# A change to a kernel

A Trainium2 kernel in Tile. Each change is traced through the code before it is run; then its result is given, and at the end why.

## The inputs

From the reference program:

~~~python
D_MODEL = 1024
BATCH = 1
SEQ = 256
DEPTH = 2
GRID_W = 64
CTX_LEN = 256
N_MIXERS = 3
N_POOL_LAYERS = len(range(0, DEPTH, N_MIXERS))
N_DIFF_LAYERS = len(range(1, DEPTH, N_MIXERS))
N_NAT_LAYERS = len(range(2, DEPTH, N_MIXERS))
D_FF = ((8 * D_MODEL // 3 + 255) // 256) * 256
N_MOD = 9
POOL_WINDOWS = (2, 4, 8, 16)
POOL_GROUPS = len(POOL_WINDOWS)
POOL_GW = D_MODEL // POOL_GROUPS
DIFF_HEADS = 8
DIFF_HD = D_MODEL // DIFF_HEADS // 2
NAT_HEADS = 16
NAT_HD = D_MODEL // NAT_HEADS
NAT_WIN_ROWS = 8
NAT_WIN_COLS = 16
ROPE_THETA = 10000.0
Q_BLOCK = 128
NORM_EPS = 1e-6
HEAD_DIM = 64
N_A_LAYERS = DEPTH // 2
N_B_LAYERS = DEPTH - N_A_LAYERS
MEM_LEN = 256
MEM_HEADS = 4
MEM_W = MEM_HEADS * HEAD_DIM
RWKV_HEADS = (D_MODEL - MEM_W) // HEAD_DIM
RWKV_W = RWKV_HEADS * HEAD_DIM
DECAY_LORA = 64
AAA_LORA = 64
GATE_LORA = 128
RWKV_SHIFT_W = 3 * RWKV_W + DECAY_LORA + AAA_LORA + GATE_LORA
A_IN_W = RWKV_SHIFT_W + MEM_W
DIL_GROUP_HEADS = 4
BLOCK = 128
def setup_inputs(seed=0):
    out = dict(first_inputs(seed))
    for name, value in second_inputs(seed + 1).items():
        if name != "x":
            out[name + "_2"] = value
    return out
def setup_inputs(seed=0):
    import zlib
    import numpy as np
    out = dict(_drawn_inputs(seed))
    spreads = {}
    factors = {'ffn_pre_norm_2': 4.526,
     'mix_norm_2': 3.098,
     'ffn_post_norm_2': 5.571,
     'mem_norm_2': 8.0,
     'mem_q_norm_2': 8.0,
     'mem_k_norm_2': 8.0,
     'a_w_up_2': 4.593,
     'a_a0_2': 3.288,
     'a_kk_scale_2': 51.008,
     'a_k_a_2': 5.88,
     'a_lnx_g_2': 26.386,
     'a_lnx_b_2': 53.551,
     'b_q_norm_2': 8.0,
     'kv_norm_2': 8.0,
     'kv_k_norm_2': 8.0,
     'rel_bias_2': 12.093}
    for name, (base, spread) in spreads.items():
        noise = np.random.default_rng([zlib.crc32(name.encode()), seed]).standard_normal(out[name].shape)
        drawn = base * np.exp(spread * noise) if base else spread * noise
        out[name] = __import__('jax').numpy.asarray(drawn.astype(out[name].dtype))
    for name, factor in factors.items():
        out[name] = (out[name] * factor).astype(out[name].dtype)
    return out
~~~

## The kernel

This version passes the check below. Parts that the changes do not touch are left out, as marked.

~~~python
import math
from contextlib import ExitStack
import concourse.bass as bass
import concourse.tile as tile
from concourse import mybir
from concourse._compat import with_exitstack
F32 = mybir.dt.float32
F32R = mybir.dt.float32r
I32 = mybir.dt.int32
U8 = mybir.dt.uint8
AF = mybir.ActivationFunctionType
ALU = mybir.AluOpType
AX = mybir.AxisListType
PSUM = bass.MemoryType.PSUM
DRAM = bass.MemoryType.DRAM
D = 1024
NC = 8
T = 256
FF = 2816
HALF = 11
EPS = 1e-6
LNX_EPS = 64e-5
LAM_INIT = 0.8 - 0.6 * math.exp(-0.3)
CONSTS = {1: [("perm", 128), ("cos", 256), ("sin", 256)],
          2: [("blk", 128), ("blk2", 2), ("smask", 256), ("gmask", 128), ("xmask", 128), ("eye", 64), ("hsel", 128)]}
NCONST = {i: sum(w for _, w in c) for i, c in CONSTS.items()}
MAGIC = 0x5F3759DF
class Core:
    def __init__(self, ctx, tc, a):
        self.tc, self.nc, self.a = tc, tc.nc, a
        self.ctx, self.scopes, self.pages, self.banks = ctx, [None] * 3, {}, {}
        self.beside = None
        self.cst = self.pool("cst", 1)
        self.res = self.pool("res", 1)
        self.smp = self.pool("smp", 2)
        self.drp = self.pool("drp", 1, space=DRAM)
        self.rawp, self.whp, self.wlp = self.pool("rawp", 2), self.pool("whp", 3), self.pool("wlp", 3)
        nc = self.nc
        self.ones = self.cst.tile([128, 128], F32, name="ones")
        nc.vector.memset(self.ones, 1.0)
        self.magic = self.cst.tile([128, 1], I32, name="magic")
        nc.vector.memset(self.magic, MAGIC)
    def pool(self, name, bufs, ctx=None, **k):
        return (ctx or self.ctx).enter_context(self.tc.tile_pool(name=name, bufs=bufs, **k))
    def stage(self, name, banks, level=2, **bufs):
        for n in range(2, level - 1, -1):
            if self.scopes[n] is not None:
                self.scopes[n].close()
                self.scopes[n] = None
        sc = self.scopes[level] = ExitStack()
        self.pages.update({r: self.pool(r + name, b, sc) for r, b in bufs.items()})
        self.banks.update({r: (self.pool("m" + r + name, b, sc, space=PSUM), r) for r, b in banks.items()})
    def close(self):
        for n in range(2, -1, -1):
            if self.scopes[n] is not None:
                self.scopes[n].close()
# ... lines 57 to 69 left out
    def load_first(self):
        nc = self.nc
        self.vecs = self.cst.tile([128, NV], F32, name="vecs")
        nc.sync.dma_start(out=self.vecs, in_=self.a["vecs"])
        self.ident = self.cst.tile([128, 128], F32, name="ident")
        nc.sync.dma_start(out=self.ident, in_=self.a["ident"])
    def side(self, **bufs):
        if self.beside is not None:
            self.beside.close()
        self.beside = ExitStack()
        self.pages.update({r: self.pool(r + "side", b, self.beside, side="right") for r, b in bufs.items()})
    def page(self, dt=F32, name="pg", n=512, role=None):
        role = role or ("g" if n > 272 else "hp")
        return self.pages[role].tile([128, n], dt, tag=role, name=name)
    def bank(self, name, role="s", n=512):
        pool, tag = self.banks[role]
        return pool.tile([128, n], F32, tag=tag, name=name)
    def mm(self, name):
        return self.bank(name, "m")
    def ms(self, name):
        return self.bank(name, "s")
    def sm(self, shape, name="sm", tag=None):
        return self.smp.tile(shape, F32, tag=tag or name, name=name)
    def wblk(self, src, n):
        nc = self.nc
        raw = self.rawp.tile([128, 2048], F32, tag="raw", name="raw")
        nc.sync.dma_start(out=raw[:, :n], in_=src)
        hi = self.whp.tile([128, 2048], F32R, tag="hi", name="whi")
        lo = self.wlp.tile([128, 2048], F32R, tag="lo", name="wlo")
        h = n // 2
        for s in (slice(0, h), slice(h, n)):
            nc.scalar.copy(out=hi[:, s], in_=raw[:, s])
            nc.vector.tensor_sub(lo[:, s], raw[:, s], hi[:, s].bitcast(F32))
        return hi, lo
    def mac3(self, out, wh, wl, xh, xl, start, stop):
        mmul = self.nc.tensor.matmul
        mmul(out, lhsT=wh, rhs=xh, start=start, stop=False)
        mmul(out, lhsT=wh, rhs=xl, start=False, stop=False)
        mmul(out, lhsT=wl, rhs=xh, start=False, stop=stop)
    def split(self, hi, lo, x):
        self.nc.scalar.copy(out=hi, in_=x)
        self.nc.vector.tensor_sub(lo, x, hi.bitcast(F32))
    def scaled_split(self, hi, lo, x, col):
        self.nc.scalar.mul(out=hi, in_=x, mul=col)
        self.nc.vector.scalar_tensor_tensor(out=lo, in0=x, scalar=col, in1=hi.bitcast(F32), op0=ALU.mult, op1=ALU.subtract)
    def rsqrt(self, out, v, n, tag="rs", times=1.0):
        nc = self.nc
        y = self.sm([128, n], tag + "_y")
        u = self.sm([128, n], tag + "_u")
        p = self.sm([128, n], tag + "_p")
        vi, yi = v.bitcast(I32), y.bitcast(I32)
        stt, tt = nc.vector.scalar_tensor_tensor, nc.vector.tensor_tensor
        nc.vector.tensor_scalar(out=yi, in0=vi, scalar1=1, scalar2=None, op0=ALU.logical_shift_right)
        nc.vector.tensor_sub(yi, self.magic.to_broadcast([128, n]), yi)
        tt(out=u, in0=y, in1=y, op=ALU.mult)
        tt(out=u, in0=u, in1=v, op=ALU.mult)
        stt(out=p, in0=u, scalar=-10 / 3, in1=u, op0=ALU.add, op1=ALU.mult)
        stt(out=y, in0=p, scalar=5.0, in1=y, op0=ALU.add, op1=ALU.mult)
        stt(out=u, in0=y, scalar=-27 / 1024 * times, in1=y, op0=ALU.mult, op1=ALU.mult)
        tt(out=u, in0=u, in1=v, op=ALU.mult)
        stt(out=out, in0=u, scalar=9 / 16 * times, in1=y, op0=ALU.add, op1=ALU.mult)
    def squares(self, x, scale=None, more=0.0):
        nc = self.nc
        acc = self.page(name="acc", n=256, role="st")
        for k in range(NC):
            q = self.page(name="sq", n=256, role="st") if k else acc
            nc.scalar.activation(out=q, in_=x[k], func=AF.Square, scale=scale(k) if scale else 1.0)
            if k == 1 and more:
                nc.vector.scalar_tensor_tensor(out=acc, in0=acc, scalar=more, in1=q, op0=ALU.add, op1=ALU.add)
            elif k:
                nc.vector.tensor_add(acc, acc, q)
        return acc
    def token_sums(self, ps, acc):
        for t in range(2):
            self.nc.tensor.matmul(ps[:, t:t + 1], lhsT=acc[:, t * 128:(t + 1) * 128], rhs=self.ones[:, 0:1], start=True, stop=True)
    def spread(self, r):
        nc = self.nc
        dg = self.page(name="dg", n=256, role="st")
        for t in range(2):
            nc.vector.tensor_scalar(out=dg[:, t * 128:(t + 1) * 128], in0=self.ident, scalar1=r[:, t:t + 1], scalar2=None, op0=ALU.mult)
        pb = self.ms("rbp")
        nc.tensor.matmul(pb[:, 0:T], lhsT=self.ones, rhs=dg, start=True, stop=True)
        rb = self.page(name="rb", n=256, role="st")
        nc.scalar.copy(out=rb, in_=pb[:, 0:T])
        return rb
    def stats(self, x, bc=True):
        nc = self.nc
        acc = self.squares(x, more=EPS * D / 128)
        ps = self.ms("ssp")
        self.token_sums(ps, acc)
        r = self.sm([128, 2], "st_r")
        self.rsqrt(r, ps[:, 0:2], 2, times=math.sqrt(D))
        return r, self.spread(r) if bc else None
    def norm_twice(self, s):
        nc = self.nc
        g = self.sm([128, NC], "fpg")
        nc.vector.tensor_tensor(out=g, in0=self.vec("final_g", 0, NC), in1=self.vec("ffn_pre_norm", 0, NC), op=ALU.mult)
        x = self.gained(s, lambda k: g[:, k:k + 1])
        acc = [self.squares(s), self.squares(s, lambda k: self.vec("final_g", k))]
        ps = self.ms("ssp")
        for i in range(2):
# ... lines 171 to 182 left out
        rb = self.spread(r)
        for k in range(NC):
            nc.vector.scalar_tensor_tensor(out=s[k], in0=s[k], scalar=self.vec("final_g", k), in1=rb, op0=ALU.mult, op1=ALU.mult)
        return x, rb2
    def modulate(self, s, i, rb, A, B, xh, xl, sl=None):
        nc = self.nc
        sl = sl or slice(i * T, i * T + T)
        for k in range(NC):
            h = self.page(name="h", n=256)
            nc.vector.scalar_tensor_tensor(out=h, in0=s[k][i], scalar=A(k), in1=rb, op0=ALU.mult, op1=ALU.mult)
            nc.scalar.activation(out=xh[k][:, sl], in_=h, func=AF.Identity, bias=B(k))
            nc.vector.scalar_tensor_tensor(out=xl[k][:, sl], in0=h, scalar=B(k), in1=xh[k][:, sl].bitcast(F32), op0=ALU.add, op1=ALU.subtract)
    def swiglu_in(self, w, j, k0, xh, xl, gh, gl, sl):
        nc = self.nc
        n = sl.stop - sl.start
        wh, wl = w
        pg, pu = self.mm("pg_"), self.bank("pu_", "f")
        for g, ps in ((0, pg), (1, pu)):
# ... lines 201 to 203 left out
        sg = self.page(name="sg", n=n)
        nc.scalar.activation(out=sg[:, :n], in_=pg[:, :n], func=AF.Silu)
        nc.vector.tensor_tensor(out=sg[:, :n], in0=sg[:, :n], in1=pu[:, :n], op=ALU.mult)
        nc.scalar.copy(out=gh[:, sl], in_=sg[:, :n])
# ... lines 208 to 212 left out
        def take(n):
            for _ in range(min(n, len(fill))):
                fill.pop(0)()
        parts = [slice(0, T), slice(T, 2 * T)]
        for half in range(2):
            g = {}
            def w1(j):
                g[j] = self.page(F32R, "gh"), self.page(F32R, "gl")
                return self.wblk(w_in[half * HALF + j], 2048)
# ... lines 222 to 239 left out
            def p2(d, w, sl):
                n = sl.stop - sl.start
                ps = self.mm("py")
                for k in range(HALF):
                    c = slice(k * 128, k * 128 + 128)
                    self.mac3(ps[:, :n], w[0][:, c], w[1][:, c], g[k][0][:, sl], g[k][1][:, sl], k == 0, k == HALF - 1)
                for i, q in enumerate(parts):
                    if q.start >= sl.start and q.stop <= sl.stop:
                        o = slice(q.start - sl.start, q.stop - sl.start)
                        nc.vector.scalar_tensor_tensor(out=s[d][i], in0=ps[:, o], scalar=gate(d, i), in1=s[d][i], op0=ALU.mult, op1=ALU.add)
# ... lines 250 to 261 left out
    def ada_setup(self):
        nc = self.nc
        cc = self.sm([128, NC, 2], "cc")
        nc.sync.dma_start(out=cc, in_=self.a["cc"])
        self.sc = self.own.tile([128, NC, 32], F32, name="sc")
        nc.vector.memset(self.sc, 0.0)
        nc.scalar.activation(out=self.sc[:, :, 0:2], in_=cc, func=AF.Silu)
        self.pick = self.own.tile([128, 2, 32], F32, name="pick")
        nc.vector.memset(self.pick, 0.0)
        for i in range(2):
            nc.vector.memset(self.pick[:, i, i:i + 1], 1.0)
        self.mod = [self.own.tile([128, 72, 2], F32, name=f"mod{l}") for l in range(2)]
    def ada_product(self, ps, c, x, start, stop):
        n = x.shape[1] // 4
        for j in range(4):
            xj = x.rearrange("p (u j c) -> p j u c", j=4, c=256)[:, j]
            self.nc.tensor.matmul(ps[32 * j:32 * j + 32, :n], lhsT=c, rhs=xj, start=start, stop=stop, tile_position=(0, 32 * j))
    def ada_cols(self, l, m, ps, units=1):
        nc = self.nc
        row = self.page(name="adr")
        nc.scalar.copy(out=row[:, :units * T], in_=ps[:, :units * T])
# ... lines 283 to 291 left out
    def ada_start(self):
        pools = [(self.rawp, "raw"), (self.whp, "hi"), (self.wlp, "lo")]
        ps = self.bank("adp", "ad")
        for k in range(NC):
            pool, tag = pools[k % 3]
            raw = pool.tile([128, 2048], F32, tag=tag, name="araw")
            self.nc.sync.dma_start(out=raw, in_=self.a["ada_w"][0, k * 128:(k + 1) * 128, 0:2048])
            self.ada_product(ps, self.sc[:, k, :], raw, k == 0, k == NC - 1)
            if k == NC - 1:
                self.ada_cols(0, 0, ps, 2)
            yield
    def ada_steps(self, l, m, direct=False):
        nc = self.nc
        box = {}
# ... lines 306 to 328 left out
    def vec(self, name, i=0, n=1):
        o = VEC[name] + i
        return self.vecs[:, o:o + n]
    def mcol(self, l, m):
        t = self.mod[l]
        return lambda k, i: t[:, m * 8 + k, i:i + 1]
    def scale_cols(self, l, n, m, name):
        t = self.own.tile([128, NC, 2], F32, name=name)
        g = self.vec("norm_g", (l * 3 + n) * 8, 8).rearrange("p (k o) -> p k o", o=1)
        self.nc.vector.scalar_tensor_tensor(out=t, in0=self.mod[l][:, m * 8:m * 8 + 8, :], scalar=1.0,
                                            in1=g.to_broadcast([128, NC, 2]), op0=ALU.add, op1=ALU.mult)
        return lambda k, i: t[:, k, i:i + 1]
    def gate_cols(self, l, m, name):
        t = self.own.tile([128, NC, 2], F32, name=name)
        self.nc.vector.tensor_scalar(out=t, in0=self.mod[l][:, m * 8:m * 8 + 8, :], scalar1=0.5, scalar2=None, op0=ALU.mult)
        return lambda k, i: t[:, k, i:i + 1]
# ... lines 345 to 359 left out
    def pool_tokens(self, s, i, z, coef):
        nc = self.nc
        for d in range(NC):
            ps = self.bank("pps", "f")
            bd = self.band[d // 2]
            for t, c in ((0, slice(0, T)), (1, slice(96, T))):
                nc.tensor.matmul(ps[:, c], lhsT=z[t, d // 4][:, (d % 4) * 128:(d % 4) * 128 + 128], rhs=bd[:, t * T + c.start:t * T + T], start=t == 0, stop=t == 1)
            nc.vector.scalar_tensor_tensor(out=s[d][i], in0=ps[:, :T], scalar=coef(d, i), in1=s[d][i], op0=ALU.mult, op1=ALU.add)
    def diff_attention(self, s, xh, xl, norm1, wqkv, wo, gate):
        nc = self.nc
        LI = LAM_INIT
# ... lines 371 to 378 left out
        nlam = self.own.tile([128, 1], F32, name="nlam")
        nc.vector.tensor_sub(nlam, le[:, 1:2], le[:, 0:1])
        nc.vector.tensor_scalar(out=nlam, in0=nlam, scalar1=-LI, scalar2=None, op0=ALU.add)
        subg = self.own.tile([128, 1], F32, name="subg")
        nc.vector.tensor_scalar(out=subg, in0=self.vec("diff_subln_g"), scalar1=1.0 - LI, scalar2=None, op0=ALU.mult)
        def rope(out, ps):
            x = self.page(name="rx", n=256, role="qt")
            nc.scalar.copy(out=x, in_=ps)
            pr = self.mm("prot")
            nc.tensor.matmul(pr[:, :T], lhsT=self.perm, rhs=x, start=True, stop=True)
            t = self.page(name="rt", n=256, role="qt")
            nc.vector.tensor_tensor(out=t, in0=pr[:, :T], in1=self.sin, op=ALU.mult)
            nc.vector.tensor_tensor(out=x, in0=x, in1=self.cos, op=ALU.mult)
            nc.vector.tensor_add(out, x, t)
        def fm(ps, w, e, sl):
            for k in range(NC):
                c = slice(k * 256 + e * 128, k * 256 + e * 128 + 128)
                self.mac3(ps, w[0][:, c], w[1][:, c], xh[k][:, sl], xl[k][:, sl], k == 0, k == NC - 1)
        def tm(ps, w, t):
            for k in range(NC):
                c = slice(k * 256, k * 256 + 256)
                sl = slice(t * 128, t * 128 + 128)
                self.mac3(ps, xh[k][:, sl], xl[k][:, sl], w[0][:, c], w[1][:, c], k == 0, k == NC - 1)
# ... lines 402 to 498 left out
    def first_block(self, s, loads):
        nc, a = self.nc, self.a
        def run(steps):
            for f in steps:
                f()
        w_in = lambda l, n: a["ffn_w_in"][l * 2 + n]
        w_out = lambda l, n: a["ffn_w_out"][l * 2 + n]
        st = {}
# ... lines 507 to 520 left out
        def parts(l, n, m):
            A, B = self.scale_cols(l, n, m + 1, f"A{l}{n}"), self.mcol(l, m)
            x = [[self.page(F32R, "x" + p, role="x") for _ in range(NC)] for p in "hl"]
            return (lambda i: self.modulate(s, i, st[i][1], lambda k: A(k, i), lambda k: B(k, i), *x), *x)
        def mixed(i):
            A, B = self.scale_cols(0, 1, 4, f"A01{i}"), self.mcol(0, 3)
            p = [self.page(F32R, "ph", role="x") for _ in range(NC)]
            self.modulate(s, i, st[i][1], lambda k: A(k, i), lambda k: B(k, i), [t[:, 0:T] for t in p], [t[:, T:2 * T] for t in p], slice(0, T))
            return p
        box = {}
        def post(*l):
            def f(i):
                st[i] = self.stats([t[i] for t in s])
                if i == 0:
                    box["x"] = parts(*l) if l else mixed(0)
                    if l:
                        box["x"][0](0)
            return f
        for l in range(2):
# ... lines 540 to 545 left out
            if l == 0:
# ... lines 547 to 550 left out
                co = self.own.tile([128, NC, 2], F32, name="pco")
# ... lines 552 to 560 left out
            else:
# ... lines 562 to 566 left out
                A, B = self.scale_cols(1, 2, 7, "A12"), self.mcol(1, 6)
# ... lines 568 to 573 left out
    def gained(self, s, gain, role="x", shift=None):
        out = []
        for k in range(NC):
            n = T + 2 if shift else T
            p = self.page(F32R, "xg", 2 * n, role=role)
            hi, lo = p[:, 0:n], p[:, n:2 * n]
            if shift:
                self.split(hi[:, T:n], lo[:, T:n], shift(k).to_broadcast([128, 2]))
            self.scaled_split(hi[:, 0:T], lo[:, 0:T], s[k], gain(k))
            out.append((hi, lo))
        return out
    def fm(self, ps, w, e, x, n=NC, wc=256):
        for k in range(n):
            c = slice(k * wc + e * 128, k * wc + e * 128 + 128)
            self.mac3(ps, w[0][:, c], w[1][:, c], *x[k], k == 0, k == n - 1)
    def tm(self, ps, w, t, x):
        for k in range(NC):
            c = slice(k * 256, k * 256 + 256)
            xt = [q[:, t * 128:t * 128 + 128] for q in x[k]]
            self.mac3(ps, *xt, w[0][:, c], w[1][:, c], k == 0, k == NC - 1)
    def ffn_one(self, s, x, rb, w_in, w_out, gate=None, parts=1, mid=None):
        nc = self.nc
        n = x[0][0].shape[1]
# ... lines 597 to 660 left out
    def query(self, ps, gain, ss, i, role, tmp=None):
        nc = self.nc
        q = self.page(name="qz", n=256, role=role)
        nc.scalar.mul(out=q, in_=ps, mul=gain)
        sq = self.page(name="qs", n=256, role=tmp)
        nc.scalar.square(out=sq, in_=ps)
        for t in range(2):
            nc.tensor.matmul(ss[:, t, 2 * i:2 * i + 2], lhsT=sq[:, t * 128:t * 128 + 128], rhs=self.blk2, start=True, stop=True)
        return q
# ... lines 670 to 686 left out
    def rwkv_mix(self, s, kv):
        nc, a = self.nc, self.a
        x = self.gained(s, lambda k: self.vec("mix_norm", k))
        r, rb = self.stats(s)
        lora = [self.page(name="lora", role="lora") for _ in range(3)]
        for i in range(3):
            nc.gpsimd.dma_start(out=lora[i], in_=a["lora"][:, i * 512:i * 512 + 512])
        up = lambda c: lora[c // 4][:, (c % 4) * 128:(c % 4) * 128 + 128]
        wa0 = self.sm([128, 12], "wa0")
        nc.vector.tensor_scalar(out=wa0, in0=self.vec("a_w0", 0, 12), scalar1=0.5, scalar2=None, op0=ALU.mult)
        mu1 = self.sm([128, 20], "mu1")
        nc.vector.tensor_scalar(out=mu1, in0=self.vec("a_shift_mu", 0, 20), scalar1=-1.0, scalar2=1.0, op0=ALU.mult, op1=ALU.add)
        w_in = a["a_w_in"]
        own = lambda name, n: self.pages["bd"].tile([128, n], F32, tag=name, name=name)
        bd = [own(f"bd{t}", 512) for t in "abk"]
        ar = [own(f"ar{z}", 768) for z in range(3)]
        for t in bd:
            nc.gpsimd.memset(t, 0.0)
        for t in ar:
            nc.gpsimd.tensor_copy(t.rearrange("p (n j) -> p n j", n=4)[:, :, 128:192],
                                  self.eye.rearrange("p (o i) -> p o i", o=1).to_broadcast([128, 4, 64]))
        lead = ["m", "l", "l", "cw", "cy", "m", "l", "l"]
        def project(c, wb):
            ps = self.bank("prw", lead.pop(0) if lead else "m")
            self.fm(ps[:, :T], wb, c % 2, x)
            return ps[:, 0:T]
        def shifted(c, wb):
            ps = project(c, wb)
            p = self.page(name="pr", n=256)
            nc.vector.tensor_tensor(out=p, in0=ps, in1=rb, op=ALU.mult)
            o = self.page(name="pj", n=256, role="pj")
            nc.scalar.mul(out=o, in_=p, mul=mu1[:, c:c + 1])
            nc.vector.scalar_tensor_tensor(out=o[:, 1:T], in0=p[:, 0:T - 1], scalar=self.vec("a_shift_mu", c), in1=o[:, 1:T], op0=ALU.mult, op1=ALU.add)
            return o
        wb = self.wblk(w_in[9], 2048)
        wa, gl = shifted(18, wb), shifted(19, wb)
        wz = self.page(name="wz", role="wz")
        nc.gpsimd.memset(wz, 0.0)
        nc.scalar.activation(out=wz[0:64, 0:T], in_=wa[0:64, :], func=AF.Tanh)
        nc.scalar.copy(out=wz[64:128, T:2 * T], in_=wa[64:128, :])
        nc.scalar.activation(out=gl, in_=gl, func=AF.Tanh, scale=0.5)
        nc.vector.tensor_scalar(out=gl, in0=gl, scalar1=1.0, scalar2=0.5, op0=ALU.add, op1=ALU.mult)
        raw, y = {}, {}
        ws = {}
        def load(c):
            if c % 2 == 0:
                ws[c // 2] = [self.wblk(w_in[n + c // 2], 2048) for n in (3, 0, 6)]
            raw[c] = [shifted(n + c, w) for n, w in zip((6, 0, 12), ws[c // 2])]
        def pair(c):
            return self.rwkv_pair(c, *raw[c], wz, gl, wa0, up, bd, ar[c % 3], y)
        ys = {}
        def part(i):
            p = self.page(F32R, "ym", role="x")
            ys[i] = p[:, 0:T], p[:, T:2 * T]
            return ys[i]
        def memory():
            wq = self.wblk(w_in[10], 2048)
            gain = self.query_gain("mem_q_norm", "mem_k_norm", 0)
            ssq = self.ms("ssq")
            sq3 = ssq[:, 0:8].rearrange("p (t n) -> p t n", t=2)
            qz = [self.query(project(20 + e, wq), gain, sq3, e, "pj") for e in range(2)]
            sc = self.query_scale(sq3, r, 4, "mq")
            for p in range(2):
                self.mem_pair(p, qz[p], sc[:, :, 2 * p:2 * p + 2], kv, part(6 + p), "g", "s", "m", ("x", "x", "hp"))
# ... lines 751 to 773 left out
    def rwkv_pair(self, c, k0, r0, v0, wa, gl, wa0, up, bd, ar, y):
        nc = self.nc
        mm = nc.tensor.matmul
        H = [slice(0, 64), slice(64, 128)]
        E0 = math.exp(-0.5)
        v4 = lambda t: t.rearrange("p (n i) -> p n i", n=4)
        tmp = lambda name, n=256, role="tm": self.page(name=name, n=n, role=role)
        hp = lambda name, role: v4(tmp(name, 256, role))
        wide = lambda name, role: v4(tmp(name, 512, role))
        bc = lambda m, w=64: m.rearrange("p (o i) -> p o i", o=1).to_broadcast([128, 4, w])
        sel = lambda t: (lambda h, n: t[h, n, :])
        tt = nc.vector.tensor_tensor
        stt = nc.vector.scalar_tensor_tensor
        bdA, bdB, bdK = (v4(t) for t in bd)
        ar = v4(ar)
        sg = self.page(name="sgm", role="sg")
        pz = self.ms("pz")
        mm(pz, lhsT=up(c), rhs=wa, start=True, stop=True)
        for i in range(2):
            nc.scalar.activation(out=sg[:, i * T:i * T + T], in_=pz[:, i * T:i * T + T], func=AF.Tanh, scale=0.5, bias=wa0[:, 6 * i + c:6 * i + c + 1])
        nc.vector.tensor_scalar(out=sg, in0=sg, scalar1=1.0, scalar2=0.5, op0=ALU.add, op1=ALU.mult)
        cs, aa = sg[:, 0:T], sg[:, T:2 * T]
        nc.vector.tensor_tensor_scan(cs, self.smask, cs, 0.0, ALU.mult, ALU.add)
        kk = tmp("kk")
# ... lines 798 to 809 left out
        nc.scalar.copy(out=rt[0:2, :], in_=kn[0:2, 0:T])
        P = tmp("P", 260).rearrange("p (n i) -> p n i", n=4)
# ... lines 812 to 816 left out
        nc.vector.tensor_copy(pc, P[:, :, 64])
        mm(kn[:, T:2 * T], lhsT=self.hsel[0:2, :], rhs=rt[0:2, :], start=True, stop=True)
        tt(out=kk, in0=kk, in1=kn[:, T:2 * T], op=ALU.mult)
        al, rh = ar[:, :, 0:64], ar[:, :, 64:128]
        stt(out=al, in0=v4(kk), scalar=-1.0, in1=P[:, :, 0:64], op0=ALU.mult, op1=ALU.mult)
        for i, h in enumerate(H):
            nc.scalar.copy(out=bdA[h, :, 64 * i:64 * i + 64], in_=al[h])
        nc.gpsimd.tensor_tensor(out=rh, in0=v4(r0), in1=P[:, :, 1:65], op=ALU.mult)
        tt(out=kk, in0=kk, in1=aa, op=ALU.mult)
        for i, h in enumerate(H):
            tt(out=bdB[h, :, 64 * i:64 * i + 64], in0=v4(kk)[h], in1=pinv[h], op=ALU.mult)
        nc.vector.tensor_scalar(out=aa, in0=aa, scalar1=-1.0, scalar2=self.vec("a_k_a", c), op0=ALU.add, op1=ALU.mult)
        stt(out=k0, in0=aa, scalar=1.0, in1=k0, op0=ALU.add, op1=ALU.mult)
        for i, h in enumerate(H):
            tt(out=bdK[h, :, 64 * i:64 * i + 64], in0=v4(k0)[h], in1=pinv[h], op=ALU.mult)
        def products(name, d):
            ps = self.bank(name, "g", 1024)
            for n in range(4):
                o = (n // 2) * 512 + (n % 2) * 192
                mm(ps[:, o:o + 192], lhsT=d[:, n, :], rhs=ar[:, n, :], start=True, stop=True)
            p4 = ps.rearrange("p (a r) -> p a r", a=2)[:, :, 0:384].rearrange("p a (b j) -> p a b j", b=2)
            return [p4[:, :, :, 64 * i:64 * i + 64] for i in range(3)]
        q4 = lambda t: t.rearrange("p (a b) i -> p a b i", a=2)
        g4 = lambda i: self.gmask[:, 64 * i:64 * i + 64].rearrange("p (o w i) -> p o w i", o=1, w=1).to_broadcast([128, 2, 2, 64])
# ... lines 841 to 844 left out
        X, TQ, QT = wide("X", "xq"), wide("TQ", "tq"), wide("QT", "xq")
        tt(out=X, in0=v4(px), in1=bc(self.xmask, 128), op=ALU.mult)
        nc.scalar.copy(out=TQ, in_=bc(self.ident, 128))
        nc.scalar.copy(out=QT, in_=bc(self.ident, 128))
        xt, rb, tb = products("pgb", bdB)
        for i, h in enumerate(H):
            nc.vector.copy_predicated(q4(TQ)[h, :, :, 64 * i:64 * i + 64],
                                      lev(0)[h, 64 * i:64 * i + 64].rearrange("p (o w i) -> p o w i", o=1, w=1).to_broadcast([64, 2, 2, 64]), xt[h])
        nc.vector.copy_predicated(QT, bc(lev(6), 128), X)
        n1, bt, m2, n2, kt, vt = (hp(n, "sc") for n in ("n1", "bt", "m2", "n2", "kt", "vt"))
        tt(out=q4(n1), in0=rb, in1=g4(1), op=ALU.mult)
        nc.scalar.copy(out=q4(bt), in_=tb)
        xk, rk, tk = products("pgk", bdK)
        tt(out=q4(m2), in0=xk, in1=g4(0), op=ALU.mult)
        tt(out=q4(n2), in0=rk, in1=g4(1), op=ALU.mult)
        nc.scalar.copy(out=q4(kt), in_=tk)
        pv = self.ms("pgv")
        for n in range(4):
            for h in H:
                mm(pv[h, n * 64:n * 64 + 64], lhsT=v0[h, n * 64:n * 64 + 64], rhs=self.ident[h, h], start=True, stop=True)
        nc.scalar.copy(out=vt, in_=v4(pv[:, 0:T]))
        stt(out=k0, in0=r0, scalar=self.vec("a_r_k", c), in1=k0, op0=ALU.mult, op1=ALU.mult)
        mm(pv[:, T:2 * T], lhsT=self.blk, rhs=k0, start=True, stop=True)
        bv = tmp("bv", 256, "sc")
        tt(out=bv, in0=pv[:, T:2 * T], in1=v0, op=ALU.mult)
        yield
        for lv in range(1, 6):
# ... lines 872 to 877 left out
            for n in range(4):
                mm(pd[:, n * 128:n * 128 + 128], lhsT=QT[:, n, :], rhs=z[:, n, :], start=True, stop=True)
            nc.vector.copy_predicated(TQ, bc(lev(lv), 128), v4(pd))
            if lv < 5:
                pe = self.bank("pel", "l")
                for n in range(4):
                    nc.tensor.transpose(pe[:, n * 128:n * 128 + 128], TQ[:, n, :], self.ident)
                nc.scalar.copy(out=QT, in_=v4(pe))
        yield
        A, R, M2, N1, N2, V, BT, KT = (sel(t) for t in (al, rh, m2, n1, n2, vt, bt, kt))
        pw, py = self.bank("pw", "cw"), self.bank("py", "cy")
        W, U, Y, S = (lambda n, p=p, o=o: p[:, o + n * 64:o + n * 64 + 64] for p in (pw, py) for o in (0, T))
        TT = lambda h, n: TQ[h, n, h]
        yt, ysum = hp("yt", "yt"), self.sm([128, 4], "ysu")
        sm = lambda name, n=4: self.sm([128, n], name)
        st = None
        for n in range(4):
            for h in H:
                if st is not None:
                    mm(W(n)[h], lhsT=A(h, n), rhs=st[h], start=True, stop=False)
                mm(W(n)[h], lhsT=M2(h, n), rhs=V(h, n), start=st is None, stop=True)
            w = self.sm([128, 64], "rw")
            nc.vector.tensor_copy(w, W(n))
            for h in H:
                mm(U(n)[h], lhsT=TT(h, n), rhs=w[h], start=True, stop=True)
            u = self.sm([128, 64], "ru")
            nc.vector.tensor_copy(u, U(n))
            if n < 3:
                for h in H:
                    mm(S(n)[h], lhsT=BT(h, n), rhs=u[h], start=True, stop=False)
                    mm(S(n)[h], lhsT=KT(h, n), rhs=V(h, n), start=False, stop=True)
                ns = self.sm([128, 64], "rs")
                if st is None:
                    nc.vector.tensor_scalar(out=ns, in0=S(n), scalar1=pc[:, n:n + 1], scalar2=None, op0=ALU.mult)
                else:
                    sp = self.sm([128, 64], "rsp")
                    nc.scalar.mul(out=sp, in_=st, mul=pc[:, n:n + 1])
                    stt(out=ns, in0=S(n), scalar=pc[:, n:n + 1], in1=sp, op0=ALU.mult, op1=ALU.add)
            for h in H:
                mm(Y(n)[h], lhsT=N1(h, n), rhs=u[h], start=True, stop=False)
                if st is not None:
                    mm(Y(n)[h], lhsT=R(h, n), rhs=st[h], start=False, stop=False)
                mm(Y(n)[h], lhsT=N2(h, n), rhs=V(h, n), start=False, stop=True)
            nc.scalar.activation(out=yt[:, n], in_=Y(n), func=AF.Identity, accum_out=ysum[:, n:n + 1])
            st = ns
        mean, var = sm("ymn"), sm("yvr")
        nc.vector.tensor_scalar(out=mean, in0=ysum, scalar1=-1.0 / 64, scalar2=None, op0=ALU.mult)
        sq = hp("ysq", "yt")
        for n in range(4):
            nc.scalar.activation(out=sq[:, n], in_=yt[:, n], func=AF.Square, bias=mean[:, n:n + 1], accum_out=var[:, n:n + 1])
        nc.vector.tensor_scalar(out=var, in0=var, scalar1=1.0 / 64, scalar2=LNX_EPS, op0=ALU.mult, op1=ALU.add)
        self.rsqrt(var, var, 4, "rv")
# ... lines 930 to 938 left out
        tt(out=o, in0=o, in1=bv, op=ALU.add)
        tt(out=o, in0=o, in1=pf[:, T:2 * T], op=ALU.mult)
        y[c] = o
    def memory_in(self, l, role, raw=None):
        nc = self.nc
        ms = [self.page(name="mem", role=raw) for _ in range(4)]
        for i in range(4):
            nc.sync.dma_start(out=ms[i], in_=self.a["mem"][:, 2 * i:2 * i + 2, :])
        mk = [ms[k // 2][:, (k % 2) * T:(k % 2) * T + T] for k in range(NC)]
        return self.gained(mk, lambda k: self.vec("mem_norm", l * 8 + k), role), self.stats(mk, bc=False)[0]
    def memory_w(self, l):
        return [self.wblk(self.a["mem_w_kv"][l][b], 2048) for b in range(2)]
    def memory_kv(self, w, x, r, tmp=None, bank="s"):
        return self.head_kv(x, r, w, 1, "mkv", tmp, bank)
    def query_gain(self, q, k, l):
        g = self.sm([128, 1], "qg")
        self.nc.vector.tensor_tensor(out=g, in0=self.vec(q, l), in1=self.vec(k, l), op=ALU.mult)
        return g
    def shared_kv(self, s):
        x = self.gained(s, lambda k: self.vec("kv_norm", k))
        r, _ = self.stats(s, bc=False)
        return self.head_kv(x, r, self.a["kv_w"], 3, "dkv")
    def bias_setup(self):
        nc, a = self.nc, self.a
        L = 383
# ... lines 964 to 971 left out
        ps = self.ms("pbias")
# ... lines 973 to 975 left out
        self.skew = self.drp.tile([12, 128, L], F32, name="skew")
        nc.gpsimd.dma_start(out=self.skew, in_=ok[0:12, 0:L].rearrange("p (o l) -> p o l", o=1).to_broadcast([12, 128, L]))
    def bias_pages(self):
        flat = self.skew.rearrange("h c l -> (h c l)")
        bt = [self.page(name="bt", n=768, role="bt") for _ in range(4)]
        for h in range(12):
            o = h * 128 * 383 + 127
            src = flat[o:o + 128 * 382].rearrange("(p c) -> p c", c=382)[:, 0:T]
            self.nc.gpsimd.dma_start(out=bt[h % 4][:, h // 4 * T:h // 4 * T + T], in_=src)
        return bt
    def dil_mix(self, s, kv, mem, bt, x, r):
        nc, a = self.nc, self.a
        gd = self.query_gain("b_q_norm", "kv_k_norm", 0)
        gm = self.query_gain("mem_q_norm", "mem_k_norm", 1)
        q, sc = {}, {}
# ... lines 991 to 1036 left out
        def memory(p, y):
            self.mem_pair(p, q[6 + p], sc[6 + p], mkv, y, "d", "pt", "po", ("dx", "dt", "ao"), 1024)
# ... lines 1039 to 1057 left out
    def pair_out(self, po, l, y, role, bank):
        nc = self.nc
        rl = self.sm([128, 4], "rl")
        nc.vector.reciprocal(rl, l)
        o = self.page(name="ao", n=256, role=role)
        nc.vector.tensor_tensor(out=o.rearrange("p (t h d) -> p h t d", h=2, d=64), in0=po[:, 0:T].rearrange("p (h t d) -> p h t d", t=2, d=64),
                                in1=rl.rearrange("p (h t o) -> p h t o", t=2, o=1).to_broadcast([128, 2, 2, 64]), op=ALU.mult)
        pt = self.bank("aot", bank)
        for t in range(2):
            nc.tensor.transpose(pt[:, t * 128:t * 128 + 128], o[:, t * 128:t * 128 + 128], self.ident)
        self.split(*y, pt[:, 0:T])
    def mem_pair(self, p, q, sc, kv, y, d, pt, po, roles, n_page=512):
        nc = self.nc
        kt, v = kv[0][0], kv[1][0]
        ps = self.bank("mps", d, 1024)
        ps = [ps[:, 0:512], ps[:, 512:1024]]
# ... lines 1074 to 1100 left out
    def second_block(self, s, mem):
        a = self.a
        def parts(n, role):
            p = [self.page(F32R, "ym", role=role) for _ in range(n)]
            return [(t[:, 0:T], t[:, T:2 * T]) for t in p]
# ... lines 1106 to 1108 left out
        post = lambda l: self.ffn_one(s, *normed("ffn_post_norm", l), a["post_w_in"][l], a["post_w_out"][l])
        self.stage("2", {}, level=0, x=8, st=5, mkv=2, cs=1, lv=1)
        self.load_consts(2)
        self.stage("ffn3", dict(m=2, s=2, f=4), g=24, hp=6)
        w = self.memory_w(0)
        x = self.norm_twice(s)
        mkv = self.memory_kv(w, *mem)
        pre(0, x, self.bias_setup)
        self.side()
        self.stage("rwkv", dict(m=1, s=1, g=1, l=2, cw=1, cy=1), hp=2, y=6, lora=3, yt=3, sg=1, pj=12, tm=11, wz=1, tq=3, xq=4, z=2, sc=19, bd=1)
        self.rwkv_mix(s, mkv)
        self.stage("dil", dict(m=2), level=1, dkv=6, bt=4, mx=8)
        self.stage("ffn4", dict(s=2, f=4), hp=6, g=24)
        post(0)
        bt = self.bias_pages()
        kv = self.shared_kv(s)
        mem = self.memory_in(1, "mx")
# ... lines 1126 to 1132 left out
VECS = [("norm_g", 48), ("ada_b", 144), ("pool_scale", 8), ("final_g", 8), ("diff_subln_g", 1), ("diff_lam", 4),
# ... lines 1134 to 1136 left out
QORDER = (0, 2, 4, 1, 3, 5, 6, 7)
VEC, NV = {}, 0
# ... lines 1139 to 1142 left out
def model_kernel(ctx, tc, a, out):
    nc = tc.nc
    with tc.manual_schedule(engines={mybir.EngineType.SP}):
        c = Core(ctx, tc, a)
        c.stage("1", dict(m=2, s=2), level=0, x=16, st=7, cs=1)
        c.own = c.pool("own", 1, c.scopes[0])
        c.ada_setup()
        c.load_first()
        sx = c.res.tile([128, NC, T], F32, name="sx")
        sc = c.pool("sctx", 1, c.scopes[0]).tile([128, NC, T], F32, name="sc")
# ... lines 1153 to 1159 left out
def _layout(i):
    import numpy as np
    def cols(v):
        return np.ascontiguousarray(v.reshape(-1, 128).T)
    def blocks(w, n=256):
        k, m = w.shape
        return np.ascontiguousarray(w.reshape(k // 128, 128, m // n, n).transpose(2, 1, 0, 3).reshape(m // n, 128, -1))
    def pairs(w):
        return np.ascontiguousarray(w.reshape(8, 128, 2, 22, 128).transpose(3, 1, 0, 2, 4).reshape(22, 128, 2048))
    def halves(w):
        return np.ascontiguousarray(w.reshape(2, 11, 128, 8, 128).transpose(0, 3, 2, 1, 4).reshape(16, 128, 1408))
    def fmaj(x):
        return np.ascontiguousarray(x.reshape(256, 8, 128).transpose(2, 1, 0))
# ... lines 1173 to 1246 left out
        lo, hi = np.clip(t - w // 2, 0, 255), np.clip(t - w // 2 + w - 1, 0, 255)
# ... lines 1248 to 1259 left out
def kernel(**inputs):
# ... lines 1261 to 1265 left out
    a = {n: nc.dram_tensor("in_" + n, v.shape, mybir.dt.from_np(v.dtype), kind="ExternalInput").ap() for n, v in arrays.items()}
    out = nc.dram_tensor("out_0", (128, NC, T), F32, kind="ExternalOutput").ap()
# ... lines 1268 to 1273 left out
~~~

## The check

Each version is built for the chip and then run in the instruction-level simulator with its race detector on. The run must end, and the outputs must be finite and agree with the reference within bounds. A version can fail by a data race, a semaphore race, a deadlock, NaN or inf, wrong values, a read of memory that it has not written, or a refusal by the build. The simulator fills memory that was never written with NaN and refuses most reads of bytes that still belong to an earlier tile. Tile gives a tile its slot at its first write; tiles of one tag take their slots in the order in which the code first writes them, while other ready work may be reordered; a deadlock over slots is found when the kernel is built. The race detector takes semaphore waits and drains, with what follows from them, as order. Queue order serves between TensorE's matmuls and transposes, except in the row-tile case below; on another engine it does not order a compute instruction's write after an earlier compute instruction's read, whatever the distance. It also counts as data races, when nothing orders them, two engines on one PSUM bank and 32-partition quadrant, reads included; two matmuls from different row tiles of one tiling mode into one bank and quadrant; and two Pool instructions in which different Q7 cores both read or both write the same 16 partitions, the cores being counted from each operand's start partition. A wait on an engine's compute instruction covers its earlier compute instructions. Most reads of SBUF or PSUM bytes last written under another tensor's name are refused, padding included.

## Change 1, to the kernel above

~~~diff
--- before.py
+++ after.py
@@ -38,6 +38,10 @@
         nc = self.nc
         self.ones = self.cst.tile([128, 128], F32, name="ones")
         nc.vector.memset(self.ones, 1.0)
+        self.pick = self.cst.tile([128, 2, 32], F32, name="pick")
+        nc.vector.memset(self.pick, 0.0)
+        for i in range(2):
+            nc.vector.memset(self.pick[:, i, i:i + 1], 1.0)
         self.magic = self.cst.tile([128, 1], I32, name="magic")
         nc.vector.memset(self.magic, MAGIC)
     def pool(self, name, bufs, ctx=None, **k):
@@ -96,9 +100,11 @@
         nc.sync.dma_start(out=raw[:, :n], in_=src)
         hi = self.whp.tile([128, 2048], F32R, tag="hi", name="whi")
         lo = self.wlp.tile([128, 2048], F32R, tag="lo", name="wlo")
-        h = n // 2
-        for s in (slice(0, h), slice(h, n)):
-            nc.scalar.copy(out=hi[:, s], in_=raw[:, s])
+        for i in range(4):
+            s = slice(i * n // 4, (i + 1) * n // 4)
+            if i % 2 == 0:
+                p = slice(i * n // 4, (i + 2) * n // 4)
+                nc.scalar.copy(out=hi[:, p], in_=raw[:, p])
             nc.vector.tensor_sub(lo[:, s], raw[:, s], hi[:, s].bitcast(F32))
         return hi, lo
     def mac3(self, out, wh, wl, xh, xl, start, stop):
@@ -128,20 +134,24 @@
         stt(out=u, in0=y, scalar=-27 / 1024 * times, in1=y, op0=ALU.mult, op1=ALU.mult)
         tt(out=u, in0=u, in1=v, op=ALU.mult)
         stt(out=out, in0=u, scalar=9 / 16 * times, in1=y, op0=ALU.add, op1=ALU.mult)
-    def squares(self, x, scale=None, more=0.0):
+    def squares(self, x, scale=None, more=0.0, apart=0):
         nc = self.nc
         acc = self.page(name="acc", n=256, role="st")
+        out = [acc]
         for k in range(NC):
             q = self.page(name="sq", n=256, role="st") if k else acc
             nc.scalar.activation(out=q, in_=x[k], func=AF.Square, scale=scale(k) if scale else 1.0)
-            if k == 1 and more:
+            if k >= NC - apart:
+                out.append(q)
+            elif k == 1 and more:
                 nc.vector.scalar_tensor_tensor(out=acc, in0=acc, scalar=more, in1=q, op0=ALU.add, op1=ALU.add)
             elif k:
                 nc.vector.tensor_add(acc, acc, q)
-        return acc
-    def token_sums(self, ps, acc):
-        for t in range(2):
-            self.nc.tensor.matmul(ps[:, t:t + 1], lhsT=acc[:, t * 128:(t + 1) * 128], rhs=self.ones[:, 0:1], start=True, stop=True)
+        return out
+    def token_sums(self, ps, parts):
+        for i, q in enumerate(parts):
+            for t in range(2):
+                self.nc.tensor.matmul(ps, lhsT=q[:, t * 128:(t + 1) * 128], rhs=self.pick[:, t, 0:2], start=i + t == 0, stop=i == len(parts) - 1 and t == 1)
     def spread(self, r):
         nc = self.nc
         dg = self.page(name="dg", n=256, role="st")
@@ -152,11 +162,11 @@
         rb = self.page(name="rb", n=256, role="st")
         nc.scalar.copy(out=rb, in_=pb[:, 0:T])
         return rb
-    def stats(self, x, bc=True):
-        nc = self.nc
-        acc = self.squares(x, more=EPS * D / 128)
+    def stats(self, x, bc=True, apart=0):
+        nc = self.nc
+        acc = self.squares(x, more=EPS * D / 128, apart=apart)
         ps = self.ms("ssp")
-        self.token_sums(ps, acc)
+        self.token_sums(ps[:, 0:2], acc)
         r = self.sm([128, 2], "st_r")
         self.rsqrt(r, ps[:, 0:2], 2, times=math.sqrt(D))
         return r, self.spread(r) if bc else None
@@ -266,10 +276,6 @@
         self.sc = self.own.tile([128, NC, 32], F32, name="sc")
         nc.vector.memset(self.sc, 0.0)
         nc.scalar.activation(out=self.sc[:, :, 0:2], in_=cc, func=AF.Silu)
-        self.pick = self.own.tile([128, 2, 32], F32, name="pick")
-        nc.vector.memset(self.pick, 0.0)
-        for i in range(2):
-            nc.vector.memset(self.pick[:, i, i:i + 1], 1.0)
         self.mod = [self.own.tile([128, 72, 2], F32, name=f"mod{l}") for l in range(2)]
     def ada_product(self, ps, c, x, start, stop):
         n = x.shape[1] // 4
@@ -530,7 +536,7 @@
         box = {}
         def post(*l):
             def f(i):
-                st[i] = self.stats([t[i] for t in s])
+                st[i] = self.stats([t[i] for t in s], apart=2)
                 if i == 0:
                     box["x"] = parts(*l) if l else mixed(0)
                     if l:
@@ -698,9 +704,10 @@
         nc.vector.tensor_scalar(out=mu1, in0=self.vec("a_shift_mu", 0, 20), scalar1=-1.0, scalar2=1.0, op0=ALU.mult, op1=ALU.add)
         w_in = a["a_w_in"]
         own = lambda name, n: self.pages["bd"].tile([128, n], F32, tag=name, name=name)
-        bd = [own(f"bd{t}", 512) for t in "abk"]
-        ar = [own(f"ar{z}", 768) for z in range(3)]
-        for t in bd:
+        both = [own(f"bd{t}", 512) for t in "bk"]
+        bd = [both + [own(f"bd{t}{z}", 512) for t in ("a", "r", "m2", "n1", "n2", "bt", "kt")] for z in range(2)]
+        ar = [own(f"ar{z}", 768) for z in range(1)]
+        for t in bd[0] + bd[1][2:]:
             nc.gpsimd.memset(t, 0.0)
         for t in ar:
             nc.gpsimd.tensor_copy(t.rearrange("p (n j) -> p n j", n=4)[:, :, 128:192],
@@ -733,7 +740,7 @@
                 ws[c // 2] = [self.wblk(w_in[n + c // 2], 2048) for n in (3, 0, 6)]
             raw[c] = [shifted(n + c, w) for n, w in zip((6, 0, 12), ws[c // 2])]
         def pair(c):
-            return self.rwkv_pair(c, *raw[c], wz, gl, wa0, up, bd, ar[c % 3], y)
+            return self.rwkv_pair(c, *raw[c], wz, gl, wa0, up, bd[c % 2], ar[c % 1], y)
         ys = {}
         def part(i):
             p = self.page(F32R, "ym", role="x")
@@ -784,7 +791,7 @@
         sel = lambda t: (lambda h, n: t[h, n, :])
         tt = nc.vector.tensor_tensor
         stt = nc.vector.scalar_tensor_tensor
-        bdA, bdB, bdK = (v4(t) for t in bd)
+        bdB, bdK, bdA, bdR, M2, N1, N2, BT, KT = (v4(t) for t in bd)
         ar = v4(ar)
         sg = self.page(name="sgm", role="sg")
         pz = self.ms("pz")
@@ -822,6 +829,8 @@
         for i, h in enumerate(H):
             nc.scalar.copy(out=bdA[h, :, 64 * i:64 * i + 64], in_=al[h])
         nc.gpsimd.tensor_tensor(out=rh, in0=v4(r0), in1=P[:, :, 1:65], op=ALU.mult)
+        for i, h in enumerate(H):
+            nc.scalar.copy(out=bdR[h, :, 64 * i:64 * i + 64], in_=rh[h])
         tt(out=kk, in0=kk, in1=aa, op=ALU.mult)
         for i, h in enumerate(H):
             tt(out=bdB[h, :, 64 * i:64 * i + 64], in0=v4(kk)[h], in1=pinv[h], op=ALU.mult)
@@ -851,13 +860,20 @@
             nc.vector.copy_predicated(q4(TQ)[h, :, :, 64 * i:64 * i + 64],
                                       lev(0)[h, 64 * i:64 * i + 64].rearrange("p (o w i) -> p o w i", o=1, w=1).to_broadcast([64, 2, 2, 64]), xt[h])
         nc.vector.copy_predicated(QT, bc(lev(6), 128), X)
-        n1, bt, m2, n2, kt, vt = (hp(n, "sc") for n in ("n1", "bt", "m2", "n2", "kt", "vt"))
-        tt(out=q4(n1), in0=rb, in1=g4(1), op=ALU.mult)
-        nc.scalar.copy(out=q4(bt), in_=tb)
+        def halves(t):
+            return [(h, q4(t)[h, :, :, 64 * i:64 * i + 64]) for i, h in enumerate(H)]
+        for h, o in halves(N1):
+            tt(out=o, in0=rb[h], in1=g4(1)[h], op=ALU.mult)
+        for h, o in halves(BT):
+            nc.scalar.copy(out=o, in_=tb[h])
         xk, rk, tk = products("pgk", bdK)
-        tt(out=q4(m2), in0=xk, in1=g4(0), op=ALU.mult)
-        tt(out=q4(n2), in0=rk, in1=g4(1), op=ALU.mult)
-        nc.scalar.copy(out=q4(kt), in_=tk)
+        for h, o in halves(M2):
+            tt(out=o, in0=xk[h], in1=g4(0)[h], op=ALU.mult)
+        for h, o in halves(N2):
+            tt(out=o, in0=rk[h], in1=g4(1)[h], op=ALU.mult)
+        for h, o in halves(KT):
+            nc.scalar.copy(out=o, in_=tk[h])
+        vt = hp("vt", "sc")
         pv = self.ms("pgv")
         for n in range(4):
             for h in H:
@@ -884,28 +900,23 @@
                     nc.tensor.transpose(pe[:, n * 128:n * 128 + 128], TQ[:, n, :], self.ident)
                 nc.scalar.copy(out=QT, in_=v4(pe))
         yield
-        A, R, M2, N1, N2, V, BT, KT = (sel(t) for t in (al, rh, m2, n1, n2, vt, bt, kt))
         pw, py = self.bank("pw", "cw"), self.bank("py", "cy")
         W, U, Y, S = (lambda n, p=p, o=o: p[:, o + n * 64:o + n * 64 + 64] for p in (pw, py) for o in (0, T))
-        TT = lambda h, n: TQ[h, n, h]
         yt, ysum = hp("yt", "yt"), self.sm([128, 4], "ysu")
         sm = lambda name, n=4: self.sm([128, n], name)
         st = None
         for n in range(4):
-            for h in H:
-                if st is not None:
-                    mm(W(n)[h], lhsT=A(h, n), rhs=st[h], start=True, stop=False)
-                mm(W(n)[h], lhsT=M2(h, n), rhs=V(h, n), start=st is None, stop=True)
+            if st is not None:
+                mm(W(n), lhsT=bdA[:, n, :], rhs=st, start=True, stop=False)
+            mm(W(n), lhsT=M2[:, n, :], rhs=vt[:, n, :], start=st is None, stop=True)
             w = self.sm([128, 64], "rw")
             nc.vector.tensor_copy(w, W(n))
-            for h in H:
-                mm(U(n)[h], lhsT=TT(h, n), rhs=w[h], start=True, stop=True)
+            mm(U(n), lhsT=TQ[:, n, :], rhs=w, start=True, stop=True)
             u = self.sm([128, 64], "ru")
             nc.vector.tensor_copy(u, U(n))
             if n < 3:
-                for h in H:
-                    mm(S(n)[h], lhsT=BT(h, n), rhs=u[h], start=True, stop=False)
-                    mm(S(n)[h], lhsT=KT(h, n), rhs=V(h, n), start=False, stop=True)
+                mm(S(n), lhsT=BT[:, n, :], rhs=u, start=True, stop=False)
+                mm(S(n), lhsT=KT[:, n, :], rhs=vt[:, n, :], start=False, stop=True)
                 ns = self.sm([128, 64], "rs")
                 if st is None:
                     nc.vector.tensor_scalar(out=ns, in0=S(n), scalar1=pc[:, n:n + 1], scalar2=None, op0=ALU.mult)
@@ -913,11 +924,10 @@
                     sp = self.sm([128, 64], "rsp")
                     nc.scalar.mul(out=sp, in_=st, mul=pc[:, n:n + 1])
                     stt(out=ns, in0=S(n), scalar=pc[:, n:n + 1], in1=sp, op0=ALU.mult, op1=ALU.add)
-            for h in H:
-                mm(Y(n)[h], lhsT=N1(h, n), rhs=u[h], start=True, stop=False)
-                if st is not None:
-                    mm(Y(n)[h], lhsT=R(h, n), rhs=st[h], start=False, stop=False)
-                mm(Y(n)[h], lhsT=N2(h, n), rhs=V(h, n), start=False, stop=True)
+            mm(Y(n), lhsT=N1[:, n, :], rhs=u, start=True, stop=False)
+            if st is not None:
+                mm(Y(n), lhsT=bdR[:, n, :], rhs=st, start=False, stop=False)
+            mm(Y(n), lhsT=N2[:, n, :], rhs=vt[:, n, :], start=False, stop=True)
             nc.scalar.activation(out=yt[:, n], in_=Y(n), func=AF.Identity, accum_out=ysum[:, n:n + 1])
             st = ns
         mean, var = sm("ymn"), sm("yvr")
@@ -1115,7 +1125,7 @@
         mkv = self.memory_kv(w, *mem)
         pre(0, x, self.bias_setup)
         self.side()
-        self.stage("rwkv", dict(m=1, s=1, g=1, l=2, cw=1, cy=1), hp=2, y=6, lora=3, yt=3, sg=1, pj=12, tm=11, wz=1, tq=3, xq=4, z=2, sc=19, bd=1)
+        self.stage("rwkv", dict(m=1, s=1, g=1, l=2, cw=1, cy=1), hp=2, y=6, lora=3, yt=3, sg=1, pj=11, tm=11, wz=1, tq=2, xq=3, z=2, sc=4, bd=1)
         self.rwkv_mix(s, mkv)
         self.stage("dil", dict(m=2), level=1, dkv=6, bt=4, mx=8)
         self.stage("ffn4", dict(s=2, f=4), hp=6, g=24)
~~~

### Trace

1. Hunks in order.
 - `Core.__init__`: `pick` [128,2,32] F32 moves to pool `cst`, with three DVE memsets.
 - `wblk`: `hi` is still copied in halves; `lo` is now subtracted in quarters.
 - `squares`: returns a list; the last `apart` squares stay separate pages of tag `st`.
 - `token_sums`: one accumulating group of [128,2] per call, with rhs `pick[:, t, 0:2]`.
 - `stats`: passes `apart` and `ps[:, 0:2]`.
 - `ada_setup`: the old `pick` in `own` goes.
 - `post`: `apart=2`.
 - `rwkv_mix`: 16 block tiles of 512 and one `ar` of 768 replace 3 and 3; `bd[c % 2]`, `ar[c % 1]`.
 - `rwkv_pair`: `bdR`, `M2`, `N1`, `N2`, `BT`, `KT` become block tiles; the chain's matmuls go from 64x64 per head to 128 rows.
 - `stage("rwkv")`: pj 12→11, tq 3→2, xq 4→3, sc 19→4.

2. `pick`: is it written before any read, with the same content? `memset(self.pick, 0.0)` and then `memset(self.pick[:, i, i:i + 1], 1.0)` run in the constructor, and `c.ada_setup()` comes after `Core(ctx, tc, a)`. The shape is the old one, so hidden readers in `ada_steps` see the same values. `cst` lives to the end, so reads in the second block are covered too, where the old `own` tile's pool would have been closed.

3. `wblk`, n=2048: i=0 copies 0:1024 and subtracts 0:512; i=1 subtracts 512:1024; i=2 copies 1024:2048 and subtracts 1024:1536; i=3 ends at 2048. For n=1408 the quarter is 352 and the last slice ends at 1408. Every `lo` quarter reads a `hi` range copied earlier, and Tile sees that read-after-write through the tile.

4. `squares` with apart=0: k>=8 never holds, so the result is `[acc]`. With apart=2: k=0 writes `acc`, k=1 adds `more`, k=2..5 add, and k=6 and 7 are appended. The `elif k == 1` order is safe since 1 < 6. Eight squares are counted once each.

5. `token_sums`: parts acc, q6, q7. The first trip (i=0, t=0) has start=True and rhs columns (1,0): column 0 gets the sum, column 1 gets 0. Then t=1, rhs (0,1), start=False adds to both. The last trip (i=2, t=1) stops. Could start=False meet clear bits? The first matmul writes both columns with start, which sets their bits, so later ones add. A matmul without `first_mm` adds where the bit is set, as the Trainium skill says of PSUM. `norm_twice` now hands lists on; its call to `token_sums` is left out, so the width of its `ps` is not visible. Two columns per call is what the old body also wrote.

6. Tag `st` has 7 slots in stage 1. For one `post`: acc, q6 and q7 stay until the matmuls, q1..q5 free after their add, then `dg` and `rb`. With an earlier `rb` held, the peak is acc, q6, q7, one passing square and one `rb`, five. The matmuls holding acc, q6 and q7 need nothing from `dg` or `rb`, so no cycle forms. Stage "2" has st=5 with apart=0 at the visible `stats` calls.

7. Are all block tiles zeroed? `bd[0] + bd[1][2:]`: bd[0] is b, k and seven tiles of z=0; bd[1][2:] is the seven of z=1. That is 16 memsets for 16 tiles. Unpacking `bdB, bdK, bdA, bdR, M2, N1, N2, BT, KT` meets the order b, k, a, r, m2, n1, n2, bt, kt. The tags are distinct (`bdb` against `bdbt0`). Later writes touch only `64 * i:64 * i + 64` on half h, so the off-diagonal blocks stay zero through reuse.

8. The new operands. `halves(t)` yields `q4(t)[h, :, :, 64i:64i+64]`, shape [64,2,2,64]; `rb[h]` and `g4(1)[h]` have that shape. DVE then has one PSUM input and one SBUF input, which is allowed. `nc.scalar.copy(out=o, in_=tb[h])` is PSUM to SBUF. `bdR[h, :, 64i:…]` takes `rh[h]`, [64,4,64], written by the Pool multiply just above; Tile orders that crossing. All partition starts are 0 or 64.

9. Chain, n=0: `st is None`, so `M2[:, 0, :]` (128x128) times `vt[:, 0, :]` (128x64), start and stop. Row (h,t) sums over both heads, but the other head's block is zero, so this equals the old pair. n=1: `bdA` starts, `M2` adds. n=3: no S group; Y is N1, bdR, N2. All tiles are full rows, so the row-tile collision rule for PSUM is not touched.

10. `TQ[:, n, :]` is now used whole; is its off-diagonal zero? It starts as `bc(self.ident, 128)`, level 0 writes only diagonal blocks, and later `pd` = QTᵀz is predicated in with `bc(lev(lv), 128)`. QT starts as the identity, with X predicated in and masked by `xmask`; if px comes from `bdA` and `bdB` it is block-diagonal. The lines making px and z are left out. The printed lines give no off-diagonal source.

11. Banks: in `py`, S(n) starts at BT and ends at KT before Y(n) starts at N1, in code order. A start clears bits over the whole bank, yet the S group is finished then and its data stay. `pw` holds W then U, ordered by the copy `w`.

12. `ar[c % 1]`: its readers are now the copies into `bdA` and `bdR` and `products`, all before the first `yield`. The printed chain reads `al` and `rh` no more, so pair c+1 writes after the last printed reader of pair c.

13. `bd[c % 2]`: `bdA` is written in the first segment of pair c+2 and read in the third segment of pair c. If the driver issued segment 1 of c+2 before segment 3 of c, the chain would read the newer pair. The order is in left-out lines of `rwkv_mix`. The old `ar[c % 3]` gave three copies, so the risk is real; but three copies also serve oldest-first issue, merely to avoid a stall. tq=2 and sc=4 (`vt` and `bv` per pair) assume the same depth of two. The printed lines show no conflict.

14. Slots: X and QT take `xq`; both end with the levels, and 3 covers one pair's X and QT and the next pair's X. `sc` now has two pages per pair instead of seven. pj=11 is `gl` plus three raw triples and one more. None of these closes a visible cycle.

15. Space in the rwkv stage. `bd` before: 3·512+3·768 = 3840 floats, 15360 B; after: 16·512+768 = 8960 floats, 35840 B; growth 20480 B. Freed: pj 1024, tq 2048, xq 2048, sc 15·1024 = 15360, in all 20480 B. Net is 0, and `pick` adds 256 B to `cst` at this stage. The full sum needs hidden tiles (`smp`, `mkv`, NV) and cannot be formed, but growth is small.

16. Weighing: no fault is shown on the printed lines. The riskiest new access is the late read of `bdA`, `bdR` and `M2` in the chain, closed as far as visible by `bd[c % 2]` with the pools also cut to two pairs. Next is the 256 B of space. The forecast is a pass, with wrong values by an overwritten block tile as the chief alternative.

Verdict before the run: it passes the check (chance of passing: 75 in 100).

### Result

The version passed the check.

## Why change 1 passed

A near version deadlocked:

~~~text
DeadlockException: Deadlock detected!
Tile qg_24995 (needed by I-24996, InstTensorTensor from kernel.py::964) is waiting for a slot of tag 'qg' (without tag= or offset=, a tile's tag is its name) of pool 'smp' (bufs=2); all of that tag's slots are held by qg_19207, qg_24993.
Tile bdb_16706 (needed by I-17259, InstTensorTensor from kernel.py::835) is waiting for a slot of tag 'bdb' (without tag= or offset=, a tile's tag is its name) of pool 'bdrwkv' (bufs=1); all of that tag's slots are held by bdb_16697.
[cut]
~~~

From that version to this one:

~~~diff
--- before.py
+++ after.py
@@ -705,5 +705,6 @@
         w_in = a["a_w_in"]
         own = lambda name, n: self.pages["bd"].tile([128, n], F32, tag=name, name=name)
-        bd = [[own(f"bd{t}", 512) for t in "bk"] + [own(f"bd{t}{z}", 512) for t in ("a", "r", "m2", "n1", "n2", "bt", "kt")] for z in range(2)]
+        both = [own(f"bd{t}", 512) for t in "bk"]
+        bd = [both + [own(f"bd{t}{z}", 512) for t in ("a", "r", "m2", "n1", "n2", "bt", "kt")] for z in range(2)]
         ar = [own(f"ar{z}", 768) for z in range(1)]
         for t in bd[0] + bd[1][2:]:
@@ -1125,5 +1126,5 @@
         pre(0, x, self.bias_setup)
         self.side()
-        self.stage("rwkv", dict(m=1, s=1, g=1, l=2, cw=1, cy=1), hp=2, y=6, lora=3, yt=2, sg=1, pj=10, tm=8, wz=1, tq=3, xq=4, z=2, sc=4, bd=1)
+        self.stage("rwkv", dict(m=1, s=1, g=1, l=2, cw=1, cy=1), hp=2, y=6, lora=3, yt=3, sg=1, pj=11, tm=11, wz=1, tq=2, xq=3, z=2, sc=4, bd=1)
         self.rwkv_mix(s, mkv)
         self.stage("dil", dict(m=2), level=1, dkv=6, bt=4, mx=8)
~~~

The place most likely to break was the pair of block tiles that both parities share. Pool `bd` has `bd=1`, so tag `bdb` owns one slot. `both = [own(f"bd{t}", 512) for t in "bk"]` makes one tile per tag and puts it in both lists. Its zeroing comes through `bd[0]`, and pairs of either parity write and read it before the first `yield`, ending with `products("pgb", bdB)` and `products("pgk", bdK)`.

The near version called `own` for "bk" inside `for z in range(2)`, giving two tiles per tag on one slot. `bd[0] + bd[1][2:]` skips the second pair, so its first write would be the `tt(out=bdB[h, ...` of an odd pair. Later even pairs still use the first tile, so it cannot be released. The message says so: `bdb_16706` waits and `bdb_16697` holds the only slot. The `qg` wait is likely a consequence.

The rule is that tiles of one tag share `bufs` slots; it comes from the message, which also names the tag, pool and count. The page counts changed too; no printed message blames them, and the rest is cut.

On a chip. No chip run of this version is shown, and a pass in the simulator leaves that open.

The trace in hindsight. The forecast was right. Step 7 decided most: 9 + 7 memsets for 2 + 14 tiles recounts to 16, with `bd[0]` carrying the shared two. Step 15 also recounts: 15360 B to 35840 B, 20480 B freed, 256 B added.

The gap is that the trace never tested the sharing of `bdB` and `bdK` between consecutive pairs, nor two tiles against the one slot of `bd=1`; step 12 made the like argument for `ar` only.

Steps 5, 10, 13 and 14 rested partly on left-out lines (the `ps` of `norm_twice`, `px` and `z`, the pair order, the page lifetimes). The pass settles these for the simulated build, and step 15's open space total.

To carry over. When a change makes per-parity copies of tiles in a pool with one buffer, check that each tag is allocated once, or that the first tile's last use precedes the second tile's first write; also check that the zeroing list reaches every tile.
